# A change to a kernel

A Trainium2 kernel in raw Bass. Each change is traced through the code before it is run; then its result is given, and at the end why.

## The inputs

From the reference program:

~~~python
D_MODEL = 1024
BATCH = 1
SEQ = 256
DEPTH = 2
DEC_BATCH = 8
DEC_SEQ = 8
PAST_LEN = 2048
PAGE_SIZE = 128
D_MIX = D_MODEL
D_A = D_MIX // 2
N_A = 64
H_A = D_A // N_A
D_B = D_MIX - D_A
H_B = 4
DK_B = D_B // H_B
R_W = 64
R_A = 64
R_G = 128
RWKV_COLS = 3 * D_A + R_W + R_A + R_G
MLSTM_COLS = 4 * D_B + 2 * H_B
IN_COLS = RWKV_COLS + MLSTM_COLS
RWKV_SPLITS = [D_A, 2 * D_A, 3 * D_A, 3 * D_A + R_W, 3 * D_A + R_W + R_A]
MLSTM_SPLITS = [2 * D_B, 3 * D_B, 4 * D_B, 4 * D_B + H_B]
CONV_W = 4
CHUNK = 64
D_FF = 2816
ALPHA = (2.0 * DEPTH) ** 0.25
BETA = (8.0 * DEPTH) ** -0.25
LN_EPS = 1e-5
GN_EPS = 64e-5
MH_EPS = 1e-6
kernel_name = 'hymba_rwkv7_mlstm_macaron_deepnorm_step'
~~~

The reference program's inputs, by name, type and shape:

~~~text
x_prompt: float32 [1, 256, 1024]
x_sample: float32 [8, 8, 1024]
state_shift: float32 [2, 8, 1792]
state_wkv: float32 [2, 8, 8, 64, 64]
state_conv: float32 [2, 8, 3, 1024]
state_C: float32 [2, 8, 4, 128, 128]
state_n: float32 [2, 8, 4, 128]
state_m: float32 [2, 8, 4]
ffn1_wg: float32 [2, 1024, 2816]
ffn1_wu: float32 [2, 1024, 2816]
ffn1_wd: float32 [2, 2816, 1024]
ln1_g: float32 [2, 1024]
ln1_b: float32 [2, 1024]
w_in: float32 [2, 1024, 3848]
mu_shift: float32 [2, 1792]
w0: float32 [2, 512]
w2: float32 [2, 64, 512]
a0: float32 [2, 512]
a2: float32 [2, 64, 512]
g2: float32 [2, 128, 512]
k_k: float32 [2, 512]
k_a: float32 [2, 512]
r_k: float32 [2, 8, 64]
gn_g: float32 [2, 512]
gn_b: float32 [2, 512]
conv_w: float32 [2, 4, 1024]
conv_b: float32 [2, 1024]
i_bias: float32 [2, 4]
f_bias: float32 [2, 4]
mh_g: float32 [2, 512]
w_out: float32 [2, 1024, 1024]
ln2_g: float32 [2, 1024]
ln2_b: float32 [2, 1024]
ffn2_wg: float32 [2, 1024, 2816]
ffn2_wu: float32 [2, 1024, 2816]
ffn2_wd: float32 [2, 2816, 1024]
ln3_g: float32 [2, 1024]
ln3_b: float32 [2, 1024]
~~~

## The kernel

This version passes the check below. Parts that the changes do not touch are left out, as marked.

~~~python
import math
from contextlib import ExitStack
import concourse.bass as bass
from concourse import mybir
ALU = mybir.AluOpType
ACT = mybir.ActivationFunctionType
F32 = mybir.dt.float32
F32R = mybir.dt.float32r
AX_X = mybir.AxisListType.X
P = 128
NEG = -1e30
E_HALF = math.exp(-0.5)
class Signal:
    def __init__(self, sem, n, head=0):
        self.sem, self.n, self.head = sem, n, head
    def by(self, L, k):
        return L * self.n + (self.head + k)
def hymba_kernel(nc, I, O):
# ... lines 19 to 22 left out
    T = TP + TS
    HA, NA = I["state_wkv"].shape[2:4]
    HB, DK = I["state_C"].shape[2:4]
# ... lines 26 to 34 left out
    CH = 64
    NPC = TP // CH
    NCH = NPC + 1
    NJ = DA // P
    NRW = 3 * NJ + 2
    NQK = 2 * DB // P
    NIN = NQK + 2 * HB + NRW
# ... lines 42 to 47 left out
    NTT = 3
    TT = [(0, P), (P, P), (2 * P, TS)]
    assert T == 320 and TP == 2 * P and NA == CH == TS and 2 * NA == P == DK and RW == CH and KT == 8 and ST == 8
    RS = 4
    NUP, NDN = 2 * NFF, NFF // 2
    FFN = NUP + 2 * NDN
    U1 = 0
    WI = U1 + FFN
    WO = WI + NIN
    U2 = WO + KT
    NPOS = U2 + FFN
# ... lines 59 to 66 left out
    with ExitStack() as ctx:
        def sb(name, shape, dt=F32):
            return ctx.enter_context(nc.sbuf_tensor(name, shape, dt))
        def signal(name, n, head=0):
            return Signal(ctx.enter_context(nc.semaphore(name)), n, head)
# ... lines 72 to 103 left out
        V_W0, V_A0, V_KK, V_KA, V_RK, V_GG, V_GB, V_MH = (NRW + NJ * i for i in range(8))
# ... lines 105 to 109 left out
        vec = sb("vec", [P, NV1 + NV2])
# ... lines 111 to 116 left out
        scratch = sb("scratch", [P, SCW])
# ... lines 118 to 147 left out
        og = area(0, HB, T)
# ... lines 149 to 180 left out
        uv = area(16584, NCH, NJ, 2, CH)
# ... lines 182 to 222 left out
        PART = [slice(q * CH, (q + 1) * CH) for q in range(2)]
        bank = [ctx.enter_context(nc.psum_tensor(f"bank{i}", [P, 512], F32)) for i in range(8)]
# ... lines 225 to 227 left out
        used = signal("used", NPOS)
# ... lines 229 to 260 left out
        out_ready = signal("out_ready", NIN - NRW)
# ... lines 262 to 291 left out
        kv_ready = signal("kv_ready", 2 * NTT)
        og_ready = signal("og_ready", 1)
        tile_mm = signal("tile_mm", NTT)
        wlog_ready = signal("wlog_ready", NTT)
        wexp_ready = signal("wexp_ready", NTT)
        tile_w = signal("tile_w", NTT)
        num_mm = signal("num_mm", NTT)
        num_ready = signal("num_ready", NTT)
# ... lines 300 to 307 left out
        hvar_ready = signal("hvar_ready", 2)
# ... lines 309 to 315 left out
        score_mm = signal("score_mm", 2 * NCH)
        score_ready = signal("score_ready", 2 * NCH)
        ati_ready = signal("ati_ready", NCH)
        bkh_ready = signal("bkh_ready", 1)
        NLV = [6] * NPC + [3]
        NSTEP = sum(NLV)
        t1_mm = signal("t1_mm", NSTEP - NCH)
        t1_ready = signal("t1_ready", NSTEP)
# ... lines 324 to 330 stand in the diff
        samples_mm = signal("samples_mm", 4)
        s0sum_ready = signal("s0sum_ready", 1)
        r_mm = signal("r_mm", NPC - 1)
# ... lines 334 to 347 left out
        gmean_ready = signal("gmean_ready", NCH)
        gdev_ready = signal("gdev_ready", NCH)
        gvar_ready = signal("gvar_ready", NCH)
# ... lines 351 to 389 left out
        def heads4(b, at=0):
            return b[:, at * NJ * CH:(at + 1) * NJ * CH].rearrange("p (j v) -> p j v", j=NJ)
# ... lines 392 to 457 left out
        def values_of_tile(pe, L, n):
            if n:
                pe.wait_ge(kv_ready.sem, kv_ready.by(L, n))
# ... lines 461 to 468 left out
        def tile_scores(pe, L, n):
            at, rows, _ = tile_views(n)
            if n == 0:
                pe.wait_ge(kv_ready.sem, kv_ready.by(L, 5))
# ... lines 473 to 488 left out
            b, at = (6, h) if h < 3 else (5, 1)
            return bank[b][:, at * (DK + 1):(at + 1) * (DK + 1)]
# ... lines 491 to 497 stand in the diff
                if n == 1:
                    pe.matmul(num_of(h, rows), qh[:, h, 0:rows], Caug[:, h, :], start=False, stop=True)
# ... lines 500 to 504 left out
        def samples_of_heads(pe, L, h):
            if h == 0:
                pe.wait_ge(c0_in.sem, c0_in.by(L, 64))
                pe.wait_ge(tile_w.sem, tile_w.by(L, NTT))
# ... lines 509 to 528 left out
        def left_over(pe, L, u):
            kind, i = LEFT[u]
            b = bank[4 + u % 3]
            if u == 0:
                pe.wait_ge(num_ready.sem, num_ready.by(L, NTT))
# ... lines 534 to 541 left out
            elif kind == "H":
# ... lines 543 to 546 left out
            elif kind == "N":
# ... lines 548 to 553 left out
            last.then_inc(left_mm.sem, 1)
        VALUES, KEYS, RVS, ENDS, MEMS = 1, 1 + NCH, 1 + 2 * NCH, 4 + 2 * NCH, 5 + 2 * NCH
        NSIDE = MEMS + SB // 2
# ... lines 557 to 568 stand in the diff
                c = k - VALUES
                for j in range(NJ):
                    for q, part in enumerate(PART):
# ... lines 572 to 574 left out
            elif k < RVS:
                if k == KEYS:
                    pe.wait_ge(bkh_ready.sem, bkh_ready.by(L, 1))
                for j in range(NJ):
                    last = pe.transpose(b[:, j * P:(j + 1) * P],
                                        bkh[:, j, k - KEYS, :, :].rearrange("p s t -> p (s t)"), ident[:, :])
            elif k < ENDS:
                for n, c in enumerate(RV[k - RVS]):
                    for j in range(NJ):
                        for q in range(2):
                            at = (n * NJ + j) * NA
                            last = pe.matmul(b[PART[1 - q], at:at + NA], scores[PART[1 - q], c, j, q, 0, :],
                                             uv[PART[1 - q], c, j, q, :], start=True, stop=True)
            elif k < MEMS:
# ... lines 589 to 591 left out
            else:
                if k == MEMS:
                    pe.wait_ge(wkv_in.sem, wkv_in.by(L, 64))
                for i in range(2):
                    for jj in range(NJ // 2):
                        at = (i * NJ // 2 + jj) * P
                        last = pe.transpose(b[:, at:at + P], wkv_rows[:, 2 * (k - MEMS) + i, jj, :], ident[:, :])
# ... lines 599 to 614 left out
        def product(pe, L, n):
            lv, c = LEVELS[n]
            pe.wait_ge(x_copied.sem, x_copied.by(L, max(LEVELS.index((lv - 1, c)) + 1, NCH - 1)))
# ... lines 618 to 636 left out
        def scores_of_chunk(pe, L, c):
            if c == 0:
                pe.wait_ge(ab_ready.sem, ab_ready.by(L, 1))
            if c < 2:
                pe.wait_ge(out_ready.sem, out_ready.by(L, NIN - NRW - 2 + 2 * c))
# ... lines 642 to 653 left out
        def own_part_of_y(pe, out, c):
            for j in range(NJ):
                for q, part in enumerate(PART):
                    last = pe.matmul(out[part, j * NA:(j + 1) * NA], scores[:, c, j, q, 1, :], uv[:, c, j, q, :],
                                     start=(j == 0), stop=False, skip_group_check=True)
# ... lines 659 to 665 stand in the diff
                    last = pe.matmul(sums[part, j, :, b * ST:(b + 1) * ST], s0[part, b, j, :],
                                     ar[part, j, NPC, :, b * ST:(b + 1) * ST], start=True, stop=True)
            if j == NJ - 1:
# ... lines 669 to 692 left out
        def samples_memory_after(pe, L, i):
# ... lines 694 to 697 left out
            for q, part in enumerate(PART):
                pe.matmul(bank[4 + j][part, :], uv[:, NPC, j, q, :], bktm[j][q], start=True, stop=False,
# ... lines 700 to 703 left out
                                     decay[part, b, j, :], start=False, stop=(b == SB - 1), skip_group_check=True)
            last.then_inc(ss_mm.sem, 1)
        def recurrence(pe, L):
# ... lines 707 to 713 stand in the diff
                    for j in range(NJ):
                        for q, part in enumerate(PART):
                            last = pe.matmul(bank[0][PART[1 - q], j * NA:(j + 1) * NA], ar[part, j, c, 0, :],
# ... lines 717 to 740 left out
                for j in range(NJ):
                    for q, part in enumerate(PART):
                        last = pe.matmul(bank[0][part, (NJ + j) * NA:(NJ + j + 1) * NA], bkt[c][:, j, q, :],
                                         uv[:, c, j, q, :], start=True, stop=True)
# ... lines 745 to 776 left out
        def tensor_mixers(pe, L):
# ... lines 778 to 789 left out
            pe.wait_ge(score_ready.sem, score_ready.by(L, 2 * NCH))
# ... lines 791 to 814 left out
        def rwkv_tile_previous(act, L, t):
            n = RT[t]
            act.wait_ge(used.sem, used.by(L, WI + t + 1))
# ... lines 818 to 822 left out
            act.activation(seqs(rm[:, n, TP:T])[:, :, 1:ST], seqs(b[:, TP:T])[:, :, 0:ST - 1], ACT.Identity,
                           scale=mu).then_inc(prev_ready.sem, 1)
        def mlstm_tile_out(act, L, t):
            kind, n = MT[t - NRW]
            act.wait_ge(used.sem, used.by(L, WI + t + 1))
            b = bank[t % RS]
            if kind == "v":
                last = act.activation(mv[:, n, :], b[:, 0:T], ACT.Copy)
            elif kind == "o":
                last = act.activation(og[:, n, :], b[:, 0:T], ACT.Copy)
            else:
                act.activation(pq[n][:, LEAD:S0C], b[:, 0:TP], ACT.Copy)
                act.activation(hist(pq[n])[:, :, LEAD:SEG], seqs(b[:, TP:T]), ACT.Copy)
                last = act.activation(ends[:, :, :, n], b[:, TP - ST:T].rearrange("p (s t) -> p s t", t=ST)[
                    :, :, ST - LEAD:ST], ACT.Copy)
            last.then_inc(out_ready.sem, 1)
# ... lines 839 to 862 left out
        def first_exponents(act, L):
# ... lines 864 to 867 left out
            act.activation(e1[:, :, :], cum[:, :, :], ACT.Exp, scale=-E_HALF).then_inc(exp_ready.sem, 1)
        def logarithms(act, L):
# ... lines 870 to 874 left out
            act.activation(kksq[:, :, :], kksq[:, :, :], ACT.Exp, scale=-0.5).then_inc(kk_norm.sem, 1)
        def second_exponents(act, L):
            act.wait_ge(cumx_ready.sem, cumx_ready.by(L, 1))
            act.activation(e2[:, :, :], e2[:, :, :], ACT.Exp, scale=-E_HALF).then_inc(exp_ready.sem, 1)
            act.activation(lw[:, :, :], cum[:, :, :], ACT.Exp, scale=E_HALF).then_inc(exp_ready.sem, 1)
        def copy_gate_columns(act, L):
            act.wait_ge(cols_turned.sem, cols_turned.by(L, 1))
            act.activation(n0[:, :, :], bank[4][:, 64:64 + SB * HB].rearrange("p (b h) -> p b h", b=SB), ACT.Copy)
            for n in range(NTT):
                rows = TT[n][1]
                src = bank[4][0:rows, n * 3 * HB:(n + 1) * 3 * HB].rearrange("p (q h) -> p q h", q=3)
                act.activation(cols[0:rows, n, 0, :], src[:, 0, :], ACT.Copy)
# ... lines 887 to 889 left out
        def copy_keys(act, L, n):
            rows = TT[n][1]
            act.wait_ge(kv_turned.sem, kv_turned.by(L, n + 1))
            for h in range(HB):
                last = act.activation(kt[0:rows, n, h, :], bank[4 + n][0:rows, h * DK:(h + 1) * DK], ACT.Identity,
                                      scale=cols[0:rows, n, 2, h:h + 1])
            if n == 2:
                for h in range(0, HB, 2):
                    last = act.activation(kt[PART[1], 2, h, :], bank[6][PART[1], h * DK:(h + 1) * DK], ACT.Identity,
                                          scale=cols[PART[1], 2, 2, h:h + 1])
            last.then_inc(kv_ready.sem, 1)
        def copy_values(act, L, n):
            rows = TT[n][1]
            act.wait_ge(kv_turned.sem, kv_turned.by(L, NTT + n + 1))
            if n == 2:
                act.activation(va[PART[1], 2, 0:HB:2, 0:DK],
                               bank[5][PART[1], :].rearrange("p (h d) -> p h d", h=HB)[:, 0:HB:2, :], ACT.Copy)
# ... lines 907 to 918 stand in the diff
            if n:
                act.activation(rexp[:, 0:HB * rows], bank[5][:, 0:HB * rows], ACT.Exp)
            act.wait_ge(wlog_ready.sem, wlog_ready.by(L, n + 1))
            act.activation(wexp[0:rows, :, 0:rows], wexp[0:rows, :, 0:rows], ACT.Exp).then_inc(wexp_ready.sem, 1)
        def copy_nums(act, L, n):
            rows = TT[n][1]
            act.wait_ge(num_mm.sem, num_mm.by(L, n + 1))
            if n == 2:
                for q, part in enumerate(PART):
                    last = act.activation(num[0:TS, n, q:HB:2, :], bank[4][part, 0:2 * (DK + 1)].rearrange(
                        "p (h d) -> p h d", h=2), ACT.Copy)
                last.then_inc(num_ready.sem, 1)
                return
            act.activation(num[0:rows, n, 0:3, :], bank[4][0:rows, 0:3 * (DK + 1)].rearrange("p (h d) -> p h d", h=3),
                           ACT.Copy)
            act.activation(num[0:rows, n, 3, :], bank[5][0:rows, 0:DK + 1], ACT.Copy).then_inc(num_ready.sem, 1)
        def head_squares(act, L, g):
# ... lines 936 to 942 stand in the diff
            act.wait_ge(hvar_ready.sem, hvar_ready.by(L, g + 1))
            rows, at = ((P, 0), (TS, 48))[g]
            n = HB * (2 - g)
            act.activation(small[0:rows, at + 24:at + 24 + n], small[0:rows, at + 16:at + 16 + n], ACT.Sqrt).then_inc(
# ... lines 947 to 955 stand in the diff
                chunks_ = RV[k - RVS]
                last = act.activation(yr[:, slot(chunks_[0]):slot(chunks_[-1]) + 1, :, :].rearrange(
                    "p c j v -> p (c j v)"), b[:, 0:len(chunks_) * NJ * NA], ACT.Copy)
            elif k < MEMS:
                for i, (s0_, s1_) in enumerate(END_ROWS):
                    rows = slice(0, (s1_ - s0_) * END_BLOCK)
                    last = act.activation(ctail[rows, i, :], b[rows, i * P:(i + 1) * P], ACT.Copy)
            else:
                i = k - MEMS
                last = act.activation(s0[:, 2 * i:2 * i + 2, :, :].rearrange("p b j v -> p (b j v)"), b[:, :],
                                      ACT.Copy)
            last.then_inc(side_copied.sem, 1)
        def copy_growth(act, L, n):
            lv, c = LEVELS[n]
            act.wait_ge(x_mm.sem, x_mm.by(L, n + 1))
            for q in range(2):
                rows = slice(0, P) if lv < NLV[c] - 1 else PART[1 - q]
                last = act.activation(xx[rows, c, q, :, :].rearrange("p j s -> p (j s)"),
                                      bank[growth_bank(n) + q][rows, 0:NJ * CH], ACT.Copy)
            last.then_inc(x_copied.sem, 1)
        SPREAD = (0, 1, 2, NPC, 3)
        def deviations(act, L, i):
            y = yr[:, slot(SPREAD[i]), :, :]
            act.wait_ge(gmean_ready.sem, gmean_ready.by(L, i + 1))
            for j in range(NJ):
                at = slot(SPREAD[i]) * NJ + j
                act.activation(y[:, j, :], y[:, j, :], ACT.Identity, bias=gnst[:, 0, at:at + 1])
# ... lines 983 to 986 left out
        def copy_memory(act, L, i):
            j = MEMORIES[i]
            act.wait_ge(ss_mm.sem, ss_mm.by(L, i + 2))
            act.activation(wkv_out[:, :, j, :], bank[4 + j][:, :].rearrange("p (b k) -> p b k", b=SB),
                           ACT.Copy).then_inc(sw_ready.sem, 1)
        def scalar_recurrence(act, L, split_hi):
            for c in range(NPC):
                if c == 2:
                    act.wait_ge(samples_mm.sem, samples_mm.by(L, 1))
                    act.activation(s0sum[:, :, :, :].rearrange("p j s t -> p (j s t)"), bank[3][:, :],
                                   ACT.Copy).then_inc(s0sum_ready.sem, 1)
                if c == 3:
                    act.wait_ge(samples_mm.sem, samples_mm.by(L, 3))
                    act.activation(uv[PART[1], NPC, :, 1, :], heads4(bank[3])[PART[1]],
                                   ACT.Copy).then_inc(us_ready.sem, 1)
                act.wait_ge(u_mm.sem, u_mm.by(L, c + 1))
                act.activation(uv[PART[1], c, :, 1, :], heads4(bank[1])[PART[1]], ACT.Copy).then_inc(u_ready.sem, 1)
                if c == 3:
                    act.wait_ge(samples_mm.sem, samples_mm.by(L, 4))
                    act.activation(yr[:, slot(NPC), :, :], heads4(bank[3]), ACT.Copy).then_inc(ys_ready.sem, 1)
                if c:
# ... lines 1008 to 1014 stand in the diff
            act.wait_ge(ss_mm.sem, ss_mm.by(L, 1))
            act.activation(pwkv_out[:, :, :], heads4(bank[1]), ACT.Copy).then_inc(sw_ready.sem, 1)
            deviations(act, L, 4)
            for part in range(2):
                cols_ = slice(0, NPC * NJ) if part == 0 else slice(NPC * NJ, NCH * NJ)
# ... lines 1020 to 1026 left out
            for j in range(NJ):
                act.wait_ge(ya_ready.sem, ya_ready.by(L, j + 1))
                act.activation(xh[:, j, :], ya[:, j, :], ACT.Copy).then_inc(ya_hi.sem, 1)
# ... lines 1030 to 1063 stand in the diff
            return t.rearrange("p j t -> p (j t)")
        def chunks(t):
            return t.rearrange("p j (c t) -> p j c t", t=CH)
        def col(at, j):
            return vec[:, at + j:at + j + 1]
        def level_mask(lv):
            return bcast(lvmask[:, lv, :].rearrange("p (o t) -> p o t", o=1), 1, NJ)
        def presets(dve, L):
            dve.tensor_scalar(omu, vec[:, V_MU:V_MU + NRW], -1.0, 1.0, ALU.mult, ALU.add)
            dve.wait_ge(hist_turned.sem, hist_turned.by(L, 1))
            dve.memset(rm[:, :, 0:1], 0.0)
            mu = vec[:, V_MU:V_MU + NRW].rearrange("p (n o) -> p n o", o=1)
# ... lines 1076 to 1189 left out
        def conv(dve, L, n):
            dve.wait_ge(out_ready.sem, out_ready.by(L, OUT_OF_QK + n + 1))
# ... lines 1192 to 1272 left out
        def head_spreads(dve, L, g):
# ... lines 1274 to 1283 left out
            dve.tensor_scalar(stat(2), stat(2), MH_EPS, None, ALU.add).then_inc(hvar_ready.sem, 1)
# ... lines 1285 to 1292 left out
        def left_over_done(dve, L, u):
# ... lines 1294 to 1303 left out
            elif kind == "H":
                at, rows = TT[i]
                if i == 0:
                    dve.wait_ge(og_ready.sem, og_ready.by(L, 1))
# ... lines 1308 to 1342 left out
        def vector_recurrence(dve, L, split_lo):
            tt, stt = dve.tensor_tensor, dve.scalar_tensor_tensor
            for c in range(NPC):
                if c:
                    dve.wait_ge(r_mm.sem, r_mm.by(L, c))
                    tt(rsb[:, :, :], heads4(bank[0]), yr[:, slot(c), :, :], ALU.add).then_inc(r_ready.sem, 1)
                if c == 3:
                    dve.wait_ge(samples_mm.sem, samples_mm.by(L, 3))
                    dve.tensor_copy(uv[PART[0], NPC, :, 0, :], heads4(bank[3])[PART[0]]).then_inc(us_ready.sem, 1)
# ... lines 1352 to 1354 left out
                dve.tensor_copy(uv[PART[0], c, :, 0, :], heads4(bank[1])[PART[0]]).then_inc(u_ready.sem, 1)
# ... lines 1356 to 1376 left out
                if c == 2:
                    dve.wait_ge(samples_mm.sem, samples_mm.by(L, 2))
                    tt(rsb_s[:, :, :], heads4(bank[3]), yr[:, slot(NPC), :, :], ALU.add).then_inc(rs_ready.sem, 1)
# ... lines 1380 to 1384 left out
            for part, (first, n) in enumerate(((0, NPC), (NPC, 1))):
                dve.wait_ge(gsd_ready.sem, gsd_ready.by(L, part + 1))
                sd = gnst[:, 1, first * NJ:(first + n) * NJ]
                dve.reciprocal(sd, sd)
                dve.drain()
                ys = yr[:, first:first + n, :, :].rearrange("p c j v -> p (c j) v")
                tt(ys, ys, bcast(sd.rearrange("p (n o) -> p n o", o=1), 2, NA), ALU.mult).then_inc(yn_ready.sem, 1)
            dve.wait_ge(yb_hi.sem, yb_hi.by(L, 1))
            tt(xl[:, NJ:KT, :], og[:, :, :], xh[:, NJ:KT, :].bitcast(F32), ALU.subtract).then_inc(yb_split.sem, 1)
# ... lines 1394 to 1407 left out
            mix_lo(dve, L, NJ - 1)
        def copy_tokens(dve, L, c):
            dve.wait_ge(side_mm.sem, side_mm.by(L, VALUES + c + 1))
# ... lines 1411 to 1417 stand in the diff
                if c < NCH:
                    tri = scmask[:, 0 if c < NPC else 1, :, :].rearrange("p (o s) t -> p o (s t)", o=1)
                    for q in range(2):
# ... lines 1421 to 1426 left out
                    dve.wait_ge(qk_ready.sem, qk_ready.by(L, NQK))
                if c:
# ... lines 1429 to 1435 stand in the diff
                if n in LOGS_AT:
                    tile_logs(dve, L, 1 + LOGS_AT.index(n))
                dve.wait_ge(t1_mm.sem, t1_mm.by(L, n - NCH + 1))
                tt(t1[:, c, :, :], heads4(bank[n % 2]), level_mask(lv), ALU.mult).then_inc(t1_ready.sem, 1)
                if n == NCH:
                    copy_tokens(dve, L, NCH - 1)
                if n in PRODUCTS_AT:
                    tile_products(dve, L, PRODUCTS_AT.index(n))
                if n in ADDED_AT:
                    memory_added(dve, L, ADDED_AT.index(n))
# ... lines 1446 to 1450 left out
                if n in MEANS_AT:
                    head_means(dve, L, MEANS_AT.index(n))
                if n in SPREADS_AT:
                    head_spreads(dve, L, SPREADS_AT.index(n))
                if n in SCALED_AT:
                    head_scaled(dve, L, SCALED_AT.index(n))
# ... lines 1457 to 1461 left out
        PRODUCTS_AT = (6, 11, 16)
        ADDED_AT = (8, 13)
# ... lines 1464 to 1470 stand in the diff
            pool.drain()
            pool.affine_select(out=ident[:, :], in_=ident[:, :], compare_op=ALU.not_equal, fill=1.0, base=0,
# ... lines 1473 to 1604 left out
        def pool_mixers(pool, L):
# ... lines 1606 to 1639 left out
            pool.wait_ge(kv_ready.sem, kv_ready.by(L, 2 * NTT))
# ... lines 1641 to 1649 left out
            pool.wait_ge(tile_mm.sem, tile_mm.by(L, NTT))
            for j in range(NJ):
                pool.tensor_tensor(decay[:, :, j, :], bcast(id64[:, :].rearrange("p (o t) -> p o t", o=1), 1, SB),
# ... lines 1653 to 1664 stand in the diff
            pool.wait_ge(hvar_ready.sem, hvar_ready.by(L, 2))
            memory_term(pool, L, 2)
            pool.wait_ge(x_copied.sem, x_copied.by(L, NSTEP))
# ... lines 1668 to 1681 left out
        def each(eng, first, count, body):
            turns = count // RS
            if turns > 1:
                with eng.Fori(0, turns) as i:
                    for u in range(RS):
                        body(first + u, i)
            else:
                for u in range(RS * turns):
                    body(first + u, 0)
            for u in range(RS * turns, count):
                body(first + u, 0)
# ... lines 1693 to 1715 left out
        def _(sp):
            tok = [I["x_prompt"][0, 0:P, :], I["x_prompt"][0, P:2 * P, :],
                   I["x_sample"].rearrange("b t d -> (b t) d")]
            for n, (_, rows) in enumerate(TT):
                sp.dma_start(xrows[0:rows, n, :], tok[n]).then_inc(rows_in[n].sem, 16)
            for L in range(DEPTH):
                def load(p, i, src):
                    slot = slot_of(L, p)
                    dst = raw[:, slot, :].rearrange("p (k n) -> p k n", n=src.shape[-1])
                    if L or p >= RS:
                        sp.wait_ge(lo_ready.sem, lo_ready.by(L, RS * i + p - RS + 1))
                    sp.dma_start(dst, src).then_inc(raw_in[slot].sem, 16)
                def columns(w, col, n=P):
                    return w[bass.ds(L, 1), :, bass.ds(col, n)].rearrange("l (k p) n -> p (l k) n", p=P)
                def ffn(base, wg, wu, wd):
# ... lines 1731 to 1736 left out
                    each(sp, base + RS, NUP - RS, up)
                    first = base + NUP
                    if L == DEPTH - 1 and base == U2:
                        sp.wait_ge(used.sem, used.by(L, WO + KT))
                        for i, name in enumerate(("ln3_g", "ln3_b")):
                            sp.dma_start(last_rows[:, i, :], I[name][L:L + 1, :].broadcast_to([P, DM])).then_inc(
                                last_rows_in.sem, 16)
                    def down(p, i):
                        src = wd[bass.ds(L, 1), bass.ds((i * RS + (p - first)) * 2 * P, 2 * P), 0:4 * P]
                        load(p, i, src.rearrange("l (k p) n -> p (l k) n", p=P))
                    each(sp, first, NDN, down)
                    for n, (k, rows, o, columns_) in enumerate(LAST_DOWN):
                        src = wd[bass.ds(L, 1), k * P:(k + rows) * P, o * P:(o + columns_) * P]
                        load(first + NDN + n, 0, src.rearrange("l (k p) n -> p (l k) n", p=P))
                ffn(U1, I["ffn1_wg"], I["ffn1_wu"], I["ffn1_wd"])
                for t in range(NIN):
                    load(WI + t, 0, columns(I["w_in"], IN_COLUMNS[t]))
                lay = lambda w: w[bass.ds(L, 1)]
                sp.wait_ge(lo_ready.sem, lo_ready.by(L, WO))
                for h in range(HB):
                    sp.dma_start(C0[:, h, :, :], lay(I["state_C"])[:, :, h, :, :].rearrange(
                        "l b d e -> d (l b) e")).then_inc(c0_in.sem, 16)
                sp.wait_ge(side_copied.sem, side_copied.by(L, VALUES))
                sp.dma_start(lay(O["p_shift"]).rearrange("l b (n p) -> (l b n) p", p=P), tail[0:NRW, :]).then_inc(
# ... lines 1761 to 1767 stand in the diff
                    sp.dma_start(lay(O["s_conv"])[:, 4 * i:4 * i + 4].rearrange("l b j (n p) -> (l b j n) p", p=P),
                                 ctail[first:first + 4 * END_BLOCK, i, :]).then_inc(ends_left.sem, 16)
                for h in range(HB):
                    sp.wait_ge(left_done.sem, left_done.by(L, LEFT.index(("C", 4 * (h // 2) + 2 + h % 2)) + 1))
                    sp.dma_start(lay(O["s_C"])[:, :, h, :, :].rearrange("l b d e -> d (l b) e"),
                                 C0[:, h, :, :]).then_inc(c_out.sem, 16)
                sp.wait_ge(c_out.sem, c_out.by(L, 64))
                each(sp, WO, KT, lambda p, i: load(p, i, columns(I["w_out"], (i * RS + (p - WO)) * P)))
                ffn(U2, I["ffn2_wg"], I["ffn2_wu"], I["ffn2_wd"])
            for c, (n, half) in enumerate(END_TILES):
                sp.wait_ge(end_done.sem, c + 1)
# ... lines 1779 to 1782 left out
                sp.dma_start(out, xrows[rows, n, cols_]).then_inc(y_out.sem, 16)
            sp.wait_ge(y_out.sem, 16 * 2 * NTT)
# ... lines 1785 to 1790 left out
        def _(pe):
# ... lines 1792 to 1805 left out
            for L in range(DEPTH):
                def chunk_of_columns(p, i, out):
# ... lines 1808 to 1810 left out
                    last.then_inc(used.sem, 1)
                def early_chunk(p, out):
# ... lines 1813 to 1817 left out
                    last.then_inc(used.sem, 1)
                def first_chunks(base, which, outs):
# ... lines 1820 to 1822 left out
                    for k in range(KT + 1):
# ... lines 1824 to 1830 left out
                        if k:
                            pe.wait_ge(x_ready.sem, x_ready.by(L, before + k))
                            for n in range(LOOK):
                                last = pe.matmul(outs[n], whi[:, slot_of(L, base + n), (k - 1) * P:k * P],
                                                 xl[:, k - 1, :], start=False, stop=(k == KT))
                                if k == KT:
                                    last.then_inc(used.sem, 1)
                def raw_chunks(base, f):
# ... lines 1839 to 1845 left out
                    for k in range(KT + 1):
# ... lines 1847 to 1864 left out
                        if k:
                            pe.wait_ge(x_ready.sem, x_ready.by(L, before + k))
                            for n in range(LOOK):
# ... lines 1868 to 1870 left out
                                if k == KT:
                                    last.then_inc(used.sem, 1)
                def chunk_of_raw(p, i, out):
# ... lines 1874 to 1876 left out
                    last.then_inc(used.sem, 1)
                def first_mixes():
# ... lines 1879 to 1883 left out
                    for k in order:
                        if k < NJ:
                            pe.wait_ge(ya_split.sem, ya_split.by(L, k + 1))
                        for n in range(LOOK):
                            last = three_passes(pe, bank[WO_BANKS[n]][:, 0:T], slot_of(L, WO + n), k * P, xh[:, k, :],
                                                xl[:, k, :], k == order[0], k == order[-1])
                            if k == order[-1]:
                                last.then_inc(used.sem, 1)
# ... lines 1892 to 1903 left out
                def ffn(base, f, which):
# ... lines 1905 to 1935 left out
                    first = base + NUP
                    def down(p, i):
                        pe.wait_ge(lo_ready.sem, lo_ready.by(L, RS * i + p + 1))
                        pe.wait_ge(hl_done.sem, hl_done.by(L, f * NFF + 2 * RS * i + 2 * (p - first) + 2))
# ... lines 1940 to 1947 left out
                        last.then_inc(used.sem, 1)
# ... lines 1949 to 1958 left out
                    for n, (k0, rows, o0, _) in enumerate(LAST_DOWN):
                        pe.wait_ge(lo_ready.sem, lo_ready.by(L, first + NDN + n + 1))
# ... lines 1961 to 1981 left out
                        last.then_inc(used.sem, 1)
# ... lines 1983 to 1990 left out
                def in_tile(t):
                    if t >= RS:
# ... lines 1993 to 1995 left out
                        else:
                            pe.wait_ge(out_ready.sem, out_ready.by(L, e - NRW + 1))
# ... lines 1998 to 2030 left out
        def _(act):
            act.wait_ge(ident_ready.sem, 1)
            act.activation(early, ident[0:1, 0:1], ACT.Copy)
            for L in range(DEPTH):
                def split_hi(p, i=0):
                    slot = slot_of(L, p)
                    act.wait_ge(raw_in[slot].sem, 16 * (i + (L * NPOS + p) // RS + 1))
                    if L or p >= RS:
                        act.wait_ge(used.sem, used.by(L, RS * i + p - RS + 1))
                    act.activation(whi[:, slot, :], raw[:, slot, :], ACT.Copy).then_inc(hi_ready.sem, 1)
# ... lines 2041 to 2044 left out
                def gain_and_bias_hi(which):
                    act.activation(rhi[:, :, T:T + 2], gain_and_bias(which), ACT.Copy).then_inc(gb_hi.sem, 1)
                def raw_hi(first, last, which):
                    g0 = V_LN + which * 2 * KT
                    for o in range(first, last):
                        act.wait_ge(z_ready.sem, z_ready.by(L, which * KT + o + 1))
                        act.activation(rhi[:, o, 0:T], z[:, o, :], ACT.Identity,
                                       scale=vec[:, g0 + o:g0 + o + 1]).then_inc(xh_ready.sem, 1)
                def root_of_variance(which, rstd):
# ... lines 2054 to 2059 left out
                    act.activation(rstd, rstd, ACT.Exp, scale=-0.5).then_inc(rstd_ready.sem, 1)
                def layer_norm(which):
                    root_of_variance(which, rstd)
                    g0 = V_LN + which * 2 * KT
                    for o in range(KT):
                        act.wait_ge(norm_ready.sem, norm_ready.by(L, which * KT + o + 1))
                        act.activation(xh[:, o, :], z[:, o, :], ACT.Identity,
                                       bias=vec[:, g0 + KT + o:g0 + KT + o + 1]).then_inc(xh_ready.sem, 1)
                    for o in range(KT):
                        act.activation(x[:, o, :], z[:, o, :], ACT.Identity,
                                       bias=vec[:, g0 + KT + o:g0 + KT + o + 1]).then_inc(xf_ready.sem, 1)
                def ffn(base, f, which, follow):
                    def up(p, i):
                        split_hi(p + LOOK, i)
                        d = p - base
                        if d % 2:
                            pair = (RS // 2) * i + d // 2
                            act.wait_ge(used.sem, used.by(L, RS * i + p))
# ... lines 2078 to 2091 left out
                    def normed(o):
                        g0 = V_LN + (2 * f - 1) % 3 * 2 * KT
                        act.wait_ge(norm_ready.sem, norm_ready.by(L, (2 * f - 1) * KT + o + 1))
                        act.activation(x[:, o, :], z[:, o, :], ACT.Identity, bias=vec[:, g0 + KT + o:g0 + KT + o + 1],
                                       scale=vec[:, g0 + o:g0 + o + 1]).then_inc(xf_ready.sem, 1)
                    def vectors():
                        act.wait_ge(vec_turned.sem, vec_turned.by(L, 1))
                        act.activation(vec[:, :], bank[0][:, 0:NV1 + NV2], ACT.Copy).then_inc(vec_ready.sem, 1)
                    raw_next = (L, f) == (0, 1)
                    if (L, f) in RAW:
# ... lines 2102 to 2104 left out
                        act.wait_ge(used.sem, used.by(L, base + NUP))
# ... lines 2106 to 2143 left out
                    elif which == 0:
                        layer_norm(which)
                if L == 0:
                    split_hi(0)
                    for k in range(KT):
                        act.wait_ge(x_turned.sem, k + 1)
                        act.activation(xh[:, k, :], bank[k][:, 0:T], ACT.Copy).then_inc(x0_hi.sem, 1)
                        act.activation(x[:, k, :], bank[k][:, 0:T], ACT.Copy).then_inc(x0_ready.sem, 1)
# ... lines 2152 to 2154 left out
                ffn(U1, 0, 0, range(WI, WI + LOOK))
                for t in range(NIN):
                    if t + LOOK < NIN:
                        split_hi(WI + t + LOOK)
# ... lines 2159 to 2162 left out
                        silu_of(act, L, t - 22)
                    if t == 3:
                        act.wait_ge(gates_mm.sem, gates_mm.by(L, 1))
# ... lines 2166 to 2173 stand in the diff
                        act.activation(rm[0:RW, 3 * NJ, :], rm[0:RW, 3 * NJ, :], ACT.Tanh).then_inc(lora_act.sem, 1)
                    if t == 6:
                        lora_out(act, L, 0)
# ... lines 2177 to 2202 left out
            for n, half in END_TILES:
                act.wait_ge(end_turned.sem, NTT * half + n + 1)
                act.activation(end_rows(n, half), bank[END_BANKS[n, half]][:, :], ACT.Identity,
                               bias=token_shift[:, n:n + 1], scale=token_root[:, n:n + 1]).then_inc(end_normed.sem, 1)
        @block.vector
        def _(dve):
            dve.nop().then_inc(up_done.sem, 2)
            dve.nop().then_inc(hl_done.sem, 2)
            def token_halves(half):
                for c in range(NTT):
                    dve.wait_ge(end_turned.sem, NTT * half + c + 1)
                    dve.bn_stats(token_parts[:, c, half, :], bank[END_BANKS[c, half]][:, :])
            for L in range(DEPTH):
# ... lines 2216 to 2220 left out
                def residual(first, last, which, c, b0, done):
                    dve.wait_ge(xf_ready.sem, xf_ready.by(L, which * KT))
                    for o in range(first, last):
                        dve.wait_ge(used.sem, used.by(L, done(o)))
# ... lines 2225 to 2284 left out
                def ffn(base, f, which, follow):
                    def up(p, i):
                        split_lo(p + LOOK, i)
                        d = p - base
                        if d % 2:
                            s = (d // 2) % 2
                            pair = f * NFF + (RS // 2) * i + d // 2
                            dve.wait_ge(used.sem, used.by(L, RS * i + p + 1))
# ... lines 2293 to 2300 left out
                    def up_raw(p, i):
# ... lines 2302 to 2308 left out
                        dve.wait_ge(used.sem, used.by(L, RS * i + p + 1))
# ... lines 2310 to 2515 left out
~~~

## The check

Each version is built for the chip and then run in the instruction-level simulator with its race detector on. The run must end, and the outputs must be finite and agree with the reference within bounds. A version can fail by a data race, a semaphore race, a deadlock, NaN or inf, wrong values, a read of memory that it has not written, or a refusal by the build. The simulator fills memory that was never written with NaN and refuses most reads of bytes that still belong to an earlier tile.

## Change 1, to the kernel above

~~~diff
--- before.py
+++ after.py
@@ -324,7 +324,8 @@
         x_mm = signal("x_mm", NSTEP)
         x_copied = signal("x_copied", NSTEP)
         side_mm = signal("side_mm", 19)
-        side_copied = signal("side_copied", 19)
+        side_copied = signal("side_copied", 19 - (NCH + 1) // 2)
+        tokens_copied = signal("tokens_copied", (NCH + 1) // 2)
         tail_out = signal("tail_out", 32)
         ends_left = signal("ends_left", 48)
         wkv_in = signal("wkv_in", 64)
@@ -491,7 +492,7 @@
         def tile_values(pe, L, n):
             at, rows, _ = tile_views(n)
             if n == 0:
-                pe.wait_ge(kv_ready.sem, kv_ready.by(L, 2 * NTT))
+                pe.wait_ge(side_copied.sem, side_copied.by(L, copied_by_scalar(KEYS)))
             pe.wait_ge(tile_w.sem, tile_w.by(L, n + 1))
             for h in range(HB):
                 pe.matmul(num_of(h, rows), wexp[0:rows, h, 0:rows], va[0:rows, n, h, :], start=True, stop=(n == 0))
@@ -557,12 +558,22 @@
         SIDE_AT = [*range(KEYS), 9, 10, 11, 13, 14, 15, 16, 17, 19, 20, 21, 23, 24]
         assert len(SIDE_AT) == NSIDE
         RV = ((0, 1), (2, 3), (NPC,))
+        def copied_by_scalar(k):
+            return k - (NCH + 1) // 2 if k >= KEYS else 1 + max(0, k - VALUES) // 2
+        def side_bank(k):
+            return bank[5] if VALUES <= k < KEYS and (k - VALUES) % 2 else bank[7]
         def side(pe, L, k):
             if k == 0:
                 pe.wait_ge(kv_ready.sem, kv_ready.by(L, 4))
+            elif VALUES + 2 <= k <= KEYS and (k - VALUES) % 2 == 0:
+                pe.wait_ge(tokens_copied.sem, tokens_copied.by(L, (k - VALUES) // 2))
+            elif k == KEYS:
+                pe.wait_ge(tokens_copied.sem, tokens_copied.by(L, (NCH + 1) // 2))
+            elif k == VALUES + 1:
+                pe.wait_ge(kv_ready.sem, kv_ready.by(L, 2 * NTT))
             else:
-                pe.wait_ge(side_copied.sem, side_copied.by(L, k))
-            b = bank[7]
+                pe.wait_ge(side_copied.sem, side_copied.by(L, copied_by_scalar(k)))
+            b = side_bank(k)
             if k < VALUES:
                 last = pe.transpose(b[0:(SB + 1) * NRW, 0:P], tails[:, :, :].rearrange("p s n -> p (s n)"), ident[:, :])
             elif k < KEYS:
@@ -659,7 +670,7 @@
             return last
         def samples_memory_products(pe, L, j):
             if j == 0:
-                pe.wait_ge(side_copied.sem, side_copied.by(L, NSIDE))
+                pe.wait_ge(side_copied.sem, side_copied.by(L, copied_by_scalar(NSIDE)))
             sums = bank[3][:, :].rearrange("p (j s t) -> p j s t", j=NJ, s=2)
             for b in range(SB):
                 for q, part in enumerate(PART):
@@ -707,7 +718,7 @@
             for c in range(NPC):
                 if c == 0:
                     pe.wait_ge(x_copied.sem, x_copied.by(L, NSTEP))
-                    pe.wait_ge(side_copied.sem, side_copied.by(L, ENDS))
+                    pe.wait_ge(side_copied.sem, side_copied.by(L, copied_by_scalar(ENDS)))
                     rhs = yr[:, slot(0), :, :]
                 else:
                     pe.wait_ge(s_ready.sem, s_ready.by(L, c))
@@ -907,12 +918,14 @@
             act.activation(va[0:rows, n, :, 0:DK], bank[(7, 4, 5)[n]][0:rows, :].rearrange("p (h d) -> p h d", h=HB),
                            ACT.Copy).then_inc(kv_ready.sem, 1)
         def output_gate(act, L):
-            act.activation(og[:, :, :], og[:, :, :], ACT.Sigmoid)
-        def output_gains(act, L):
-            act.drain()
-            for h in range(HB):
-                last = act.activation(og[:, h, :], og[:, h, :], ACT.Identity, scale=vec[:, V_MH + h:V_MH + h + 1])
-            last.then_inc(og_ready.sem, 1)
+            act.activation(og[:, 0:HB - 1, :], og[:, 0:HB - 1, :], ACT.Sigmoid)
+            act.wait_ge(used.sem, used.by(L, WI + NIN))
+            act.activation(og[:, HB - 1, :], bank[(NIN - 1) % RS][:, 0:T], ACT.Sigmoid).then_inc(out_ready.sem, 1)
+        def output_gains(act, L, first, last):
+            for h in range(first, last):
+                gained = act.activation(og[:, h, :], og[:, h, :], ACT.Identity, scale=vec[:, V_MH + h:V_MH + h + 1])
+            if last == HB:
+                gained.then_inc(og_ready.sem, 1)
         def tile_weights(act, L, n):
             rows = TT[n][1]
             act.wait_ge(tile_mm.sem, tile_mm.by(L, n + 1))
@@ -936,7 +949,7 @@
             rows, tiles, n, stat, heads, wide = head_views(g)
             act.wait_ge(hmean_ready.sem, hmean_ready.by(L, g + 1))
             if g == 0:
-                act.wait_ge(side_copied.sem, side_copied.by(L, RVS))
+                act.wait_ge(side_copied.sem, side_copied.by(L, copied_by_scalar(RVS)))
             act.activation(hsq[0:rows, 0:n * DK].rearrange("p (h d) -> p h d", d=DK), heads[:, :, 0:DK],
                            ACT.Square).then_inc(hsq_ready.sem, 1)
         def head_roots(act, L, g):
@@ -947,9 +960,13 @@
                 hsd_ready.sem, 1)
         def copy_side(act, L, k):
             act.wait_ge(side_mm.sem, side_mm.by(L, k + 1))
-            b = bank[7]
+            b = side_bank(k)
             if k < VALUES:
                 last = act.activation(tail[:, :], b[0:(SB + 1) * NRW, 0:P], ACT.Copy)
+            elif k < KEYS:
+                for q in range(2):
+                    rows = PART[1 - q]
+                    last = act.activation(uv[rows, k - VALUES, :, q, :], heads4(b)[rows], ACT.Copy)
             elif k < RVS:
                 last = act.activation(bkt[k - KEYS][:, :, :, :].rearrange("p j q n -> p (j q n)"), b[:, :], ACT.Copy)
             elif k < ENDS:
@@ -1008,7 +1025,7 @@
                     deviations(act, L, c - 1)
                 act.wait_ge(y_mm.sem, y_mm.by(L, c + 1))
                 act.activation(yr[:, slot(c), :, :], heads4(bank[2]), ACT.Copy).then_inc(y_ready.sem, 1)
-                if c == 1:
+                if c == 0:
                     act.wait_ge(left_done.sem, left_done.by(L, NLEFT))
                     act.activation(xh[:, NJ:KT, :], og[:, :, :], ACT.Copy).then_inc(yb_hi.sem, 1)
             deviations(act, L, 3)
@@ -1030,34 +1047,35 @@
                 if j == 0:
                     copy_memory(act, L, 3)
         def scalar_mixers(act, L, split_hi):
+            act.drain()
+            output_gains(act, L, 0, 2)
             for n in range(NTT):
                 copy_keys(act, L, n)
             for n in range(NTT):
                 copy_values(act, L, n)
+                if n == 0:
+                    output_gains(act, L, 2, HB)
             act.preload_act_table_set("natural_log_exp_and_others")
             for n in range(NSTEP):
                 if n < NCH:
                     copy_growth(act, L, n)
-                if n in SIDE_AT and not VALUES <= SIDE_AT.index(n) < KEYS:
+                if n in SIDE_AT and SIDE_AT.index(n) not in range(VALUES, KEYS, 2):
                     copy_side(act, L, SIDE_AT.index(n))
                 if n in WEIGHTS_AT:
                     tile_weights(act, L, WEIGHTS_AT.index(n))
                 if n >= NCH:
                     copy_growth(act, L, n)
-                if n == GATE_AT:
-                    output_gate(act, L)
-                if n == GAINS_AT:
-                    output_gains(act, L)
                 if n in NUMS_OUT_AT:
                     copy_nums(act, L, NUMS_OUT_AT.index(n))
                 if n in SQUARES_AT:
                     head_squares(act, L, SQUARES_AT.index(n))
+                if n == SQUARES_AT[0]:
+                    act.preload_act_table_set("sqrt_and_others")
                 if n in ROOTS_AT:
                     head_roots(act, L, ROOTS_AT.index(n))
             scalar_recurrence(act, L, split_hi)
         WEIGHTS_AT = (4, 9, 14)
         NUMS_OUT_AT = (7, 12, 19)
-        GATE_AT, GAINS_AT = 16, 17
         SQUARES_AT = (17, 20)
         ROOTS_AT = (19, 22)
         def flat(t):
@@ -1411,7 +1429,7 @@
             for q in range(2):
                 rows = PART[1 - q]
                 last = dve.tensor_copy(uv[rows, c, :, q, :], heads4(bank[7])[rows])
-            last.then_inc(side_copied.sem, 1)
+            last.then_inc(tokens_copied.sem, 1)
         def vector_mixers(dve, L, split_lo):
             tt = dve.tensor_tensor
             for c in range(NCH + 1):
@@ -1429,7 +1447,7 @@
                     dve.wait_ge(ati_ready.sem, ati_ready.by(L, c))
                     tt(t1[:, c - 1, :, :], ati[:, c - 1, :, :], level_mask(0), ALU.mult).then_inc(t1_ready.sem, 1)
             tile_logs(dve, L, 0)
-            for c in range(NCH - 1):
+            for c in range(0, NCH - 1, 2):
                 copy_tokens(dve, L, c)
             for n in range(NCH, NSTEP):
                 lv, c = LEVELS[n]
@@ -1464,7 +1482,7 @@
         QUERIES_AT = 17
         INTER_AT = 17
         MEANS_AT = (17, 20)
-        SPREADS_AT = (18, 21)
+        SPREADS_AT = (19, 21)
         SCALED_AT = (20, 23)
         def make_identity(pool):
             pool.memset(ident[:, :], 0.0)
@@ -1653,12 +1671,13 @@
                                    bcast(dlast[:, j, NPC:NPC + SB].rearrange("p (b o) -> p b o", o=1), 2, NA),
                                    ALU.mult)
             pool.drain()
-            pool.wait_ge(side_copied.sem, side_copied.by(L, RVS))
+            pool.wait_ge(side_copied.sem, side_copied.by(L, copied_by_scalar(RVS)))
             masked_values(pool, L, 0)
             pool.wait_ge(num_mm.sem, num_mm.by(L, NTT))
             masked_values(pool, L, 1)
             pool.drain()
-            pool.wait_ge(side_copied.sem, side_copied.by(L, MEMS))
+            pool.wait_ge(side_copied.sem, side_copied.by(L, copied_by_scalar(MEMS)))
+            pool.wait_ge(hvar_ready.sem, hvar_ready.by(L, 1))
             memory_term(pool, L, 1)
             pool.wait_ge(left_mm.sem, left_mm.by(L, 10))
             memory_term(pool, L, 3)
@@ -1761,7 +1780,7 @@
                     tail_out.sem, 16)
                 sp.dma_start(lay(O["s_shift"]).rearrange("l b (n p) -> (l b n) p", p=P),
                              tail[NRW:(SB + 1) * NRW, :]).then_inc(tail_out.sem, 16)
-                sp.wait_ge(side_copied.sem, side_copied.by(L, MEMS))
+                sp.wait_ge(side_copied.sem, side_copied.by(L, copied_by_scalar(MEMS)))
                 sp.dma_start(lay(O["p_conv"]).rearrange("l b j (n p) -> (l b j n) p", p=P),
                              ctail[0:END_BLOCK, 0, :]).then_inc(ends_left.sem, 16)
                 for i, first in enumerate((END_BLOCK, 0)):
@@ -2166,8 +2185,10 @@
                         act.activation(gate_parts, bank[4][:, 0:T], ACT.Copy).then_inc(gates_copied.sem, 1)
                     if t < NRW:
                         rwkv_tile_previous(act, L, t)
+                    elif t < NIN - 1:
+                        mlstm_tile_out(act, L, t)
                     else:
-                        mlstm_tile_out(act, L, t)
+                        output_gate(act, L)
                     if t == 2:
                         act.wait_ge(shift_ready.sem, shift_ready.by(L, 2))
                         act.activation(rm[:, 3 * NJ + 1, :], rm[:, 3 * NJ + 1, :], ACT.Sigmoid)
~~~

### Trace

1. The hunks, in order.
- Signals: `side_copied` shrinks from 19 to 16 per layer; new `tokens_copied`, 3 per layer.
- `tile_values`: the tile 0 wait moves from `kv_ready` 6 to `side_copied` `copied_by_scalar(KEYS)`.
- `side`: new waits; `side_bank` puts two value chunks in bank 5, the rest in bank 7.
- `samples_memory_products`, `recurrence`, `head_squares`, pool, sp: counts go through `copied_by_scalar`.
- `output_gate`: sigmoid of `og[:, 0:3]`, then bank 1 straight into `og[:, 3]`; `output_gains` is split.
- `copy_side`: a branch writing `uv` from ScalarE.
- `scalar_recurrence`: the `xh` copy moves from c = 1 to c = 0.
- `scalar_mixers`: drain, early gains, side filter, sqrt table preload.
- `copy_tokens`: increments `tokens_copied`, called for c = 0, 2, 4.
- `SPREADS_AT` 18 becomes 19; pool gains a `hvar_ready` wait; tile loop calls `output_gate` at t = 29.

2. Constants: NCH = 5, NJ = 4, NRW = 14, NQK = 8, NIN = 30. VALUES 1, KEYS 6, RVS 11, ENDS 14, MEMS 15, NSIDE 19. `SIDE_AT` has 6 + 13 = 19 entries. ScalarE skips `range(1, 6, 2)` = 1, 3, 5, so it copies 16 sides: 0, 2, 4, 6..18. VectorE makes 3 copies: `range(0, 4, 2)` gives c = 0, 2, and `copy_tokens(dve, L, NCH - 1)` gives c = 4. Both sizes match, so `by(L, k)` is exact for layer 1.

3. `copied_by_scalar`: k = 1 gives 1, 2 gives 1, 3 and 4 give 2, 5 and 6 give 3, 7 gives 4, 11 gives 8, 15 gives 12, 19 gives 16. The count of {0, 2, 4, 6, ...} below k agrees each time. The sp line still using `side_copied.by(L, VALUES)` asks for 1, the tail copy. Each semaphore has one incrementing engine in the printed code.

4. Does `side` overwrite an unread bank? k = 1 waits `side_copied` 1: tail read from bank 7. k = 2 matches `k == VALUES + 1` and waits `kv_ready` 6: the last value copy has read bank 5. k = 3 waits `tokens_copied` 1: side 1 is out of bank 7. k = 4 waits `side_copied` 2: side 2 is out of bank 5. k = 5 waits tokens 2, k = 6 waits tokens 3, k = 7 waits `side_copied` 4. Each wait frees the bank written next.

5. Does bank 5 meet mLSTM traffic? `tile_scores(0)` waits only `kv_ready` 5, while `copy_values(2)` may still read bank 5. `tile_weights` reads bank 5 only `if n:`. `tile_values(0)` puts head 3 in bank 5 (`copy_nums` reads it there) and now waits `side_copied` 3, the copy of side 4. The lost `kv_ready` 6 wait was already met by TensorE at side 2. The steps of `tile_scores(1)` and `tile_values(0)` on TensorE are left out. ScalarE forms `wexp` of tile 0 at step 4, after its copy of side 4, and `tile_products` follows at VectorE step 6, which fits an issue after side 4.

6. Can the side chain lock? ScalarE at step 2 needs `x_mm` 3 and `side_mm` 3; TensorE side 2 needs only `kv_ready` 6, incremented before the ScalarE loop. TensorE side 4 needs ScalarE's step 2. VectorE's `copy_tokens(0)` needs `side_mm` 2, c = 2 needs 4, and TensorE side 3 needs tokens 1. At ScalarE step 4 `copy_side(4)` precedes `tile_weights(0)`, and side 4 needs no tile weight. No cycle in the printed waits.

7. The new ScalarE `uv` write uses the same halves, `PART[1 - q]`, and view as VectorE's. PSUM read and SBUF write are legal for ScalarE. Readers: the RV products come after TensorE has waited tokens 3 and `side_copied` 4. Pool's wait for 8 reaches the VectorE chunks transitively, since side 6 was issued after tokens 3. `uv` is an area of `scratch`; could ScalarE now write it before VectorE finishes with overlaid bytes? TensorE waits `score_ready` 10 before this phase. `tile_logs` 1 and 2 run while `uv` is live, so their buffers cannot lie under it. The address of `ati` is left out.

8. `output_gate` at t = 29: 29 % 4 = 1, so bank 1 after `used` WI + 30, the wait and bank `mlstm_tile_out` had. `out_ready` still gets 16 increments. The entry `MT[15]` is left out; the new store needs it to be ("o", 3).

9. Same-engine hazard: `mlstm_tile_out` writes `og[:, n, :]` in the preceding tiles, then `act.activation(og[:, 0:HB - 1, :], ...)` reads them. The Trainium skill's VectorE page reports a same-engine read-after-write with no semaphore as unsafe, with a ScalarE case beside it, and says an intervening VectorE op removed the VectorE one. Is there an order here? The only printed wait in `output_gate` follows the read. The tile loop has `silu_of(act, L, t - 22)`, whose body and the lines around it are left out, so a drain or covering wait is neither shown nor excluded. This is the most exposed access. If the last two of the four "o" tiles end the list, the nearest writer is t = 28, with `silu_of(7)` probably between. The question stays open.

10. Gains: `act.drain()` opens `scalar_mixers` before the first `output_gains`, so both sigmoids have landed. Heads 0, 1, then 2, 3 are each scaled once, and `og_ready` is incremented once at `last == HB`. Reader "H" waits `og_ready`. `vec` was ready long before.

11. `SPREADS_AT` 19: VectorE writes `t1` of step 19, then spreads 0, incrementing `hvar_ready` to 1. ScalarE at 19 does `copy_nums(2)`, then `head_roots(0)`, which waits for 1. `head_scaled(0)` is at 20, after the means of group 1 that need `num_ready` 3, incremented before the roots. No loop. Pool's new `hvar_ready` 1 wait keeps `memory_term(1)` after the moved spreads; nothing printed at VectorE step 19 or earlier waits on that term.

12. `scalar_recurrence` at c = 0 now waits `left_done` NLEFT. It stalls for ever only if a left-over needs a later ScalarE copy. TensorE and VectorE placement of the left-overs is left out. Before that wait ScalarE has done `u_ready` 1 and `y_ready` 1, so every chunk 0 duty is done; a left-over placed inside chunk 1 after the u copy would hang. The printed lines do not show such a placement. The target `xh[:, NJ:KT]` is written one chunk earlier.

13. Table preload: the last Exp of this phase is `tile_weights(2)` at step 14, and the sqrt set is loaded after the squares at 17; Copy, Identity, Square and Sqrt follow. The skill says copy and identity sit in every set and names `sqrt_and_others`. `head_squares(0)` waits for 8, already issued by ScalarE itself by step 17.

14. Weighing. Counts, bank turns, `uv` readers and step order all close. The riskiest new access is the in-place sigmoid of `og[:, 0:3]` right after the tile copies; what would close it is not printed, and next comes the earlier `left_done` wait. The `act.drain()` closes only the gains. Neither open point is shown to fail, so the forecast is a pass, with a data race as the main alternative.

Verdict before the run: it passes the check (chance of passing: 68 in 100).

### Result

The version failed with a data race.

~~~text
RaceCondition: Single-core race (core 0)
READ(scratch) without proper synchronization with prior op WRITE(scratch) which is Activation instruction #285, but this READ is only synchronized with Activation instructions through #282.
Prior Instruction I-10095 : ACT Activation wait:S[used]>=95 out=[dt.float32@scratch_set+640:[[27760, 128], [1, 320]]] in=[dt.float32@bank0_set:[[512, 128], [1, 320]], 0, 1, 0] func=ActivationFunctionType.Copy  update:S[out_ready]++1
Current Instruction I-10099 : ACT Activation out=[dt.float32@scratch_set:[[27760, 128], [1, 960]]] in=[dt.float32@scratch_set:[[27760, 128], [1, 960]], 0, 1, 0] func=ActivationFunctionType.Sigmoid 
~~~

## Trying a fix

Step 9 found it: write #285 is the layer 0 copy of tile t = 28 (`used` 95 = 66 + 29, bank 0), offset 640 = `og[:, 2, :]`. The sigmoid's 960 columns read it, ordered only through #282. A drain must precede that sigmoid; the later `used` wait orders nothing here.

~~~diff
--- before.py
+++ after.py
@@ -919,4 +919,5 @@
                            ACT.Copy).then_inc(kv_ready.sem, 1)
         def output_gate(act, L):
+            act.drain()
             act.activation(og[:, 0:HB - 1, :], og[:, 0:HB - 1, :], ACT.Sigmoid)
             act.wait_ge(used.sem, used.by(L, WI + NIN))
~~~

The drain puts all earlier ScalarE writes, #285 included, before the in-place sigmoid in both layers. It adds no count and no space, and it waits for ScalarE alone, so it closes no loop of waits. The gains keep their own drain. What may still show is a fault hidden so far: the earlier `left_done` wait at c = 0, or ScalarE's `uv` writes over bytes of `scratch` still in use. Neither is shown to fail, so a pass is likelier. Chance of passing: 81 in 100.

The patched version passed the check.

The pass confirms that the missing order was the only fault the check still met, and that the earlier `left_done` wait does not deadlock there; the patched version was not run on a chip. The patch cures the fault and keeps the whole change, giving up any overlap of the sigmoid with unfinished ScalarE work. "A drain must precede that sigmoid" is too strong: waiting there for `out_ready.by(L, NIN - NRW - 1)` would order the read too.

## Why change 1 failed

The deciding rule, from the message and the Trainium skill's VectorE page: program order alone on ScalarE or VectorE does not make a read-after-write safe.

In the kernel before the change the gate ran at `GATE_AT` 16, behind TensorE's wait for all 16 `out_ready` increments and ScalarE's later `x_mm` waits.

Harm on a chip is unclear. The skill's stale tile tail was measured on VectorE, and its ScalarE case is an accumulator output used as `scale`. Here the read reaches head 2 only after 640 elements, and another instruction may lie between.

The trace in hindsight. Step 9 named the nearest writer at t = 28 and the missing wait, then left the question open. Step 14 turned that into a pass with "Neither open point is shown to fail". The assumption was that an unprinted drain, or the body of `silu_of`, might supply the order.

The printed code pointed the other way. The old first line of `output_gains` was `act.drain()`, needed after the old sigmoid. The change moved a drain to the top of `scalar_mixers` but put none in front of the sigmoid, which now follows its writers closely, in the tile loop instead of in the level loop. A read with no wait before it in its own function, just behind same-engine writes, deserved the verdict.

Step 12's other open point, the earlier `left_done` wait at c = 0, is also in the patched version, which did not deadlock. Step 8's need for the last tile to be head 3 of "o" is likewise consistent with that pass. The counts in steps 2 to 4 recount correctly.

To carry over. When an in-place ScalarE operation is moved up to just behind the ScalarE instructions that write its input, look for a drain or a covering wait before its read; a wait placed after the read, or a drain further on, does not order it.
